# A change to a kernel

A Trainium2 kernel in Tile. Each change is traced through the code before it is run; then its result is given, and at the end why.

## The inputs

From the reference program:

~~~python
D_MODEL = 1024
BATCH = 1
SEQ = 1024
DEPTH = 1
CHUNK = 64
Q_BLOCK = 128
POOL_WIDTH = D_MODEL // 2
POOL_WINDOWS = (2, 4, 8, 16)
N_POOL_GROUPS = len(POOL_WINDOWS)
POOL_GROUP = POOL_WIDTH // N_POOL_GROUPS
SB_HEAD_DIM = 64
SB_HEADS = (D_MODEL // 2) // SB_HEAD_DIM
SB_WIDTH = SB_HEADS * SB_HEAD_DIM
IN_WIDTH = POOL_WIDTH + 3 * SB_WIDTH
N_BRANCHES = 2
D_FF = 4 * D_MODEL
RMS_EPS = 1e-6
kernel_name = "hybrid_pool_stickbreak_block"
_drawn_inputs = setup_inputs
def setup_inputs(seed: int = 0) -> dict:
    key = jax.random.key(seed)
    ks = jax.random.split(key, 20)
    f32 = jnp.float32
    nrm = lambda k, shape, fan_in: jax.random.normal(k, shape, f32) * (fan_in ** -0.5)
    gain = lambda k, n: 1.0 + 0.02 * jax.random.normal(k, (n,), f32)
    return {
        "x": jax.random.normal(ks[0], (BATCH, SEQ, D_MODEL), f32),
        "g_pre_mix": gain(ks[1], D_MODEL),
        "w_in": nrm(ks[2], (D_MODEL, IN_WIDTH), D_MODEL),
        "w_pool_mix": nrm(ks[3], (N_POOL_GROUPS, POOL_GROUP, POOL_GROUP), POOL_GROUP),
        "pool_scale": gain(ks[4], POOL_WIDTH),
        "w_br_pool": nrm(ks[5], (POOL_WIDTH, D_MODEL), POOL_WIDTH),
        "w_br_sb": nrm(ks[6], (SB_WIDTH, D_MODEL), SB_WIDTH),
        "w_gate": nrm(ks[7], (D_MODEL, N_BRANCHES * D_MODEL), D_MODEL),
        "b_gate": 0.01 * jax.random.normal(ks[8], (N_BRANCHES * D_MODEL,), f32),
        "w_out": nrm(ks[9], (D_MODEL, D_MODEL), D_MODEL),
        "g_post_mix": gain(ks[10], D_MODEL),
        "g_pre_mlp": gain(ks[11], D_MODEL),
        "w_up": nrm(ks[12], (D_MODEL, D_FF), D_MODEL),
        "w_down": nrm(ks[13], (D_FF, D_MODEL), D_FF),
        "g_post_mlp": gain(ks[14], D_MODEL),
    }
def setup_inputs(seed=0):
    import zlib
    import numpy as np
    out = dict(_drawn_inputs(seed))
    spreads = {}
    factors = {'g_pre_mix': 3.071,
     'pool_scale': 13.29,
     'b_gate': 23.428,
     'g_post_mix': 10.557,
     'g_pre_mlp': 37.414,
     'g_post_mlp': 60.537}
    for name, (base, spread) in spreads.items():
        noise = np.random.default_rng([zlib.crc32(name.encode()), seed]).standard_normal(out[name].shape)
        drawn = base * np.exp(spread * noise) if base else spread * noise
        out[name] = __import__('jax').numpy.asarray(drawn.astype(out[name].dtype))
    for name, factor in factors.items():
        out[name] = (out[name] * factor).astype(out[name].dtype)
    return out
~~~

## The kernel

This version passes the check below. Parts that the changes do not touch are left out, as marked.

~~~python
import contextlib
import itertools
import concourse.bass as bass
import concourse.tile as tile
from concourse import mybir
F32 = mybir.dt.float32
F32R = mybir.dt.float32r
BF16 = mybir.dt.bfloat16
AF = mybir.ActivationFunctionType
ALU = mybir.AluOpType
PSUM = bass.MemoryType.PSUM
DRAM = bass.MemoryType.DRAM
VS = 33
LAG = 4
ROWS = (7, 6, 5, 4, 3, 2, 1, 0)
WS = {7: 7.0, 6: 6.2, 5: 5.4, 4: 4.6, 3: 3.0, 2: 2.2, 1: 1.5, 0: 0.8}
P = 128
H = 512
NK = 8
EPS = 1e-6
TABLES = "natural_log_exp_and_others"
N_U, N_QK, N_V, N_G, N_BR, N_OUT, N_UP, N_DN = 4, 8, 4, 16, 8, 8, 32, 32
O_U = 0
O_QK = O_U + N_U
O_V = O_QK + N_QK
O_G = O_V + N_V
O_BR = O_G + N_G
O_OUT = O_BR + N_BR
O_UP = O_OUT + N_OUT
O_DN = O_UP + N_UP
N_W = O_DN + N_DN
V_PRE_MIX, V_POST_MIX, V_PRE_MLP, V_POST_MLP, V_PSC, V_BG, N_VEC = 0, 8, 16, 24, 32, 36, 52
class Block:
    def __init__(self, tc, x, w, wmix, vec, eye, eyeb, maskb, rcnt, out):
        self.tc, self.nc = tc, tc.nc
        self.x, self.w, self.wmix, self.vec, self.out = x, w, wmix, vec, out
        self.consts = (eye, rcnt)
        self.next_prep = 0
        self.prepped = {}
        self.side, self.side_at, self.steps = None, None, 0
        self.pin = False
        self.marks = []
    def prep(self, key, g, cols=None):
        nc = self.nc
        hi = self.wp.tile([P, 1024], F32R, name="whi", tag="whi", bufs=3)
        lo = self.wp.tile([P, 1024], F32R, name="wlo", tag="wlo", bufs=3)
        raw = self.wp.tile([P, 1024], F32, name="wraw", tag="wraw", bufs=2)
        cols = slice(0, 1024) if cols is None else cols
        nc.sync.dma_start(raw[:, cols], self.w[g][:, cols])
        nc.scalar.copy(hi[:, cols], raw[:, cols])
        self.last_lo = nc.vector.tensor_sub(lo[:, cols], raw[:, cols], hi[:, cols].bitcast(F32)).ins
        self.prepped[key] = (hi, lo)
    def weights(self, key, ahead=1):
        i = self.order_at[key]
        while self.next_prep <= min(i + ahead, len(self.order) - 1):
            self.prep(*self.order[self.next_prep])
            self.next_prep += 1
        return self.prepped[key]
    @staticmethod
    def pair(i):
        return i, i + 16
    def set_order(self, order):
        self.order = order
        self.order_at = {o[0]: i for i, o in enumerate(order)}
        assert len(self.order_at) == len(order)
    def mm3(self, ps, terms, first=True, last=True):
        nc = self.nc
        n = len(terms)
        for i, (wh, wl, rh, rl) in enumerate(terms):
            if self.pin and len(self.marks) >= LAG:
                with self.tc.issue_after(self.marks[-LAG].ins):
                    nc.tensor.matmul(ps, wh, rh, start=first and i == 0, stop=False)
            else:
                nc.tensor.matmul(ps, wh, rh, start=first and i == 0, stop=False)
            nc.tensor.matmul(ps, wh, rl, start=False, stop=False)
            self.last_mm = nc.tensor.matmul(ps, wl, rh, start=False, stop=last and i == n - 1).ins
    def dense_steps(self, ps, wt, rhs, c0=0, cn=H):
        wh, wl = wt
        rh, rl = rhs
        for k in range(NK):
            a, b, c = slice(k * P, k * P + P), slice(c0, c0 + cn), (k == 0, k == NK - 1)
            self.mm3(ps, [(wh[:, a], wl[:, a], rh[:, k, b], rl[:, k, b])], *c)
            self.tick()
            yield
    def dense(self, ps, wt, rhs, c0=0, cn=H):
        for _ in self.dense_steps(ps, wt, rhs, c0, cn):
            pass
    def beside(self, gen):
        self.side, self.steps = gen, 0
        self.side_at = next(gen, None)
    def tick(self):
        self.steps += 1
        while self.side_at is not None and self.steps >= self.side_at:
            self.side_at = next(self.side, None)
    def finish_side(self):
        while self.side_at is not None:
            self.side_at = next(self.side, None)
    def rstd(self, ms, pool, tmp, n=H, bufs=2, out=None, b=None):
        nc = self.nc
        y = out if out is not None else pool.tile([P, H], F32, name="ny", tag="ny", bufs=bufs)[:, :n]
        b = b if b is not None else pool.tile([P, H], F32, name="nb", tag=tmp[0], bufs=tmp[1])[:, :n]
# ... lines 102 to 111 left out
    def channel_sum(self, ps, acc, pool, tag, bufs):
        nc = self.nc
        hi, lo = (pool.tile([P, H], F32R, name=f"acc_{n}", tag=tag, bufs=bufs) for n in ("hi", "lo"))
        nc.scalar.copy(hi, acc)
        nc.vector.tensor_sub(lo, acc, hi.bitcast(F32))
        nc.tensor.matmul(ps, self.ones_r, hi, start=True, stop=False)
        nc.tensor.matmul(ps, self.ones_r, lo, start=False, stop=True)
    def build(self):
# ... lines 120 to 127 left out
        order += [(("out", 1, e), O_OUT + e, both) for e in range(8)]
        order += [(("up", i), O_UP + self.pair(i)[0]) for i in range(16)]
        self.set_order(order)
        cp = tc.alloc_tile_pool(name="const", bufs=1, side="left")
        self.wp = tc.alloc_tile_pool(name="weights", bufs=1, side="left")
        self.big = tc.alloc_tile_pool(name="big", bufs=1, side="left")
        dp = tc.alloc_tile_pool(name="scratch", bufs=1, space=DRAM)
        self.gscr = [dp.tile([P, 1024], F32, name=f"gscr{i}") for i in range(16)]
        self.yscr = [[dp.tile([P, 1024], F32R, name=f"yscr{i}_{j}") for j in range(2)] for i in range(4)]
        self.pscr = [[dp.tile([P, 4, H], F32, name=f"pscr{i}_{j}") for i in range(4)] for j in range(2)]
        self.ascr = [[dp.tile([P, 4, H], F32, name=f"ascr{f}_{h}") for h in range(2)] for f in range(8)]
        self.tscr = [dp.tile([P, 4, H], F32, name=f"tscr{f}") for f in range(4)]
        self.wscr = [[dp.tile([P, 4, 512], F32, name=f"wscr{n}_{q}") for q in range(4)] for n in range(4)]
        self.wsums = self.weight_sums()
        self.uscr = [dp.tile([P, 1024], F32, name=f"uscr{i}") for i in range(4)]
        self.qscr = [[dp.tile([P, 2, 1024], F32, name=f"qscr{i}_{j}") for j in range(4)] for i in range(2)]
        self.vscr = dp.tile([1 + P * NK, H], F32, name="vscr")
        self.sscr = [dp.tile([P, 1024], F32, name=f"sscr{t}") for t in range(NK)]
        self.bscr = [[dp.tile([P, H], F32, name=f"bscr{e}_{h}") for h in range(2)] for e in range(8)]
        self.xscr = [[dp.tile([P, H], F32, name=f"xscr{h}_{e}") for e in range(8)] for h in range(2)]
        self.vt = cp.tile([P, N_VEC], F32, name="vt")
        nc.scalar.preload_act_table_set(TABLES)
        self.ones_r = cp.tile([P, P], F32R, name="ones")
        self.ones = self.ones_r.bitcast(F32)
        self.pad = cp.tile([P, 8], F32, name="pad")
        self.eps = cp.tile([P, 1], F32, name="eps")
        nc.vector.memset(self.eps, EPS)
        self.gn = cp.tile([P, 32], F32, name="gn")
        self.eye = cp.tile([P, P], F32, name="eye")
        self.past = cp.tile([P, 1024], mybir.dt.uint8, name="past")
        self.rcnt = cp.tile([P, 16], F32, name="rcnt")
        self.rp = tc.alloc_tile_pool(name="row", bufs=1, side="left")
        self.rb = [self.rp.tile([P, H], F32, name=f"rb{h}") for h in range(2)]
        self.rcol = cp.tile([P, NK], F32, name="rcol")
        self.vlast = cp.tile([P, 8, NK], F32, name="vlast")
        edge = tc.alloc_tile_pool(name="edge", bufs=1, side="right")
        self.edge = edge.tile([P, 24], F32, name="edge")
        self.dps = tc.alloc_tile_pool(name="att_d", bufs=2, space=PSUM)
        self.zps = tc.alloc_tile_pool(name="att_z", bufs=1, space=PSUM)
        self.mx = tc.alloc_tile_pool(name="mx", bufs=1, side="right")
        self.turn = 0
        self.op7, self.sw, self.heads = {}, {}, {}
        self.phase_in()
# ... lines 171 to 177 left out
    def phase_in(self):
        tc, nc = self.tc, self.nc
        kw = dict(side="right", reuse_waits="tile")
        self.tops = tc.alloc_tile_pool(name="tops", bufs=1, side="right")
        early = {
            n: self.tops.tile([P, 4, H], F32, name=f"early_{n}", tag=n) for n in ("t2_hi", "t2_lo", "t4_hi", "t4_lo")
        }
        pa = tc.alloc_tile_pool(name="in_a", bufs=1, side="right")
        parts = {(h, k): pa.tile([P, 2, H], F32, name=f"x{h}_{k}") for h in range(2) for k in range(0, 6 + 2 * (h == 0), 2)}
        parts[1, 6] = self.mx.tile([P, 2, H], F32, name="x1_6", tag="m3")
        xs = [[parts[h, k - k % 2][:, k % 2, :] for k in range(NK)] for h in range(2)]
        mean = early["t2_lo"][:, 0, :P]
        nc.vector.memset(mean, 1.0 / 1024.0)
        nc.vector.tensor_copy(self.ones_r, mean)
        def load(h, k, n):
            nc.sync.dma_start(parts[h, k - k % 2][:, k % 2 : k % 2 + n, :], self.x[h][:, k : k + n, :])
        us = []
        for g in range(3):
            if g < 2:
                raw = self.wp.tile([P, 1024], F32, name="wraw", tag="wraw", bufs=2)
            else:
                raw = early["t2_hi"][:, 0:2, :].rearrange("p k n -> p (k n)")
            us.append((
                raw,
                self.wp.tile([P, 1024], F32R, name="whi", tag="whi", bufs=3),
                self.wp.tile([P, 1024], F32R, name="wlo", tag="wlo", bufs=3),
# ... lines 204 to 206 left out
        def load_w(eng, g, a, b):
            return eng.dma_start(us[g][0][:, a:b], self.w[O_U + g][:, a:b])
        for g in range(3):
            load_w(nc.gpsimd, g, 0, 256)
        load(0, 0, 1)
        nc.sync.dma_start(self.vt, self.vec)
        nc.vector.tensor_scalar(out=self.gn, in0=self.vt[:, 0:32], scalar1=-0.5, scalar2=None, op0=ALU.mult)
        load(0, 1, 1)
        load_w(nc.sync, 0, 256, 512)
        load(0, 2, 1)
        load_w(nc.sync, 1, 256, 512)
        load_w(nc.sync, 2, 256, 512)
        load(0, 3, 1)
        load_w(nc.sync, 0, 512, 1024)
        load(0, 4, 2)
        load_w(nc.sync, 1, 512, 1024)
        load_w(nc.sync, 2, 512, 1024)
        load(0, 6, 2)
        for a, b in ((0, 256), (256, 512), (512, 1024)):
            for raw, hi, lo in us:
                nc.scalar.copy(hi[:, a:b], raw[:, a:b])
                nc.vector.tensor_sub(lo[:, a:b], raw[:, a:b], hi[:, a:b].bitcast(F32))
        for k in range(0, NK, 2):
            load(1, k, 2)
        for t, src in zip((self.eye, self.rcnt), self.consts):
            nc.sync.dma_start(t, src)
        nc.gpsimd.memset(self.pad, 0.0)
        nc.gpsimd.dma_start(self.vscr[0:1, :].rearrange("o (p n) -> (o p) n", p=P), self.pad[:, 0:4])
        nc.gpsimd.memset(self.vlast, 0.0)
        past = early["t2_hi"][:, 2:4, :].rearrange("p k n -> p (k n)")
# ... lines 237 to 244 left out
        idle = self.zps.tile([P, H], F32, name="idle", tag="o", bufs=1)
# ... lines 246 to 250 left out
        for h in range(2):
            hi = self.big.tile([P, NK, H], F32R, name=f"hT_hi{h}", tag=f"big_hi{h}")
            lo = self.big.tile([P, NK, H], F32R, name=f"hT_lo{h}", tag=f"big_lo{h}")
            hT.append((hi, lo))
            for k in range(NK):
                g = self.gn[:, k : k + 1]
                nc.scalar.activation(hi[:, k, :], xs[h][k], AF.Copy, scale=g)
# ... lines 258 to 260 left out
                )
            for k in range(NK):
                sq = next(squares) if k else accs[h]
                nc.scalar.activation(sq, xs[h][k], AF.Square)
                if k:
                    nc.vector.tensor_add(accs[h], accs[h], sq)
        def stats(h):
            ms = self.zps.tile([P, H], F32, name="ms", tag="o", bufs=1)
            nc.tensor.matmul(ms, self.ones, accs[h], start=True, stop=True)
            self.rstd(ms, None, None, out=self.rb[h], b=early["t4_hi"][:, 2 + h, :])
        def columns(h):
            rt = self.zps.tile([P, H], F32, name="rt", tag="o", bufs=1)
            for j in range(4):
                nc.tensor.transpose(rt[:, j * P : j * P + P], self.rb[h][:, j * P : j * P + P], self.eye)
            nc.vector.tensor_copy(
                self.rcol[:, 4 * h : 4 * h + 4].rearrange("p (j o) -> p j o", o=1),
                rt.rearrange("p (j o) -> p j o", o=P)[:, :, 0:1],
            )
        def evac():
            self.turn += 1
            return self.mx.tile([P, H], F32, name="ev", tag=f"m{self.turn % 3}")
        def u_out(g, ps):
            for h, d in ps:
                s = evac()
                nc.vector.tensor_mul(s, d, self.rb[h])
                nc.gpsimd.dma_start(self.uscr[g][:, h * H : h * H + H], s)
        d2 = [self.dps.tile([P, H], F32, name="du", tag="d") for _ in range(2)]
        zu = [self.zps.tile([P, H], F32, name="zu", tag="z", bufs=3) for _ in range(3)]
        zu.append(self.zps.tile([P, H], F32, name="zu", tag="at", bufs=2))
        dst = [d2, zu[:2], zu[2:]]
        gens = [self.dense_steps(dst[g][0], self.weights(("u", g), 0), hT[0]) for g in range(3)]
        for k in range(NK):
            for g in gens:
                next(g)
        for g in gens:
            next(g, None)
        def stats_side():
            yield 2
            stats(0)
            yield 14
            stats(1)
        for g in range(3):
# ... lines 303 to 306 left out
        for g in range(3):
            u_out(g, list(enumerate(dst[g])))
        vw = [None] * 4
        def v_weights(m):
            raw = self.wp.tile([P, 1024], F32, name="wraw", tag="wraw", bufs=2)
            j, k = m // 2, 2 * (m % 2)
            for grp in range(2):
                nc.sync.dma_start(
                    raw.rearrange("p (k g n) -> p k g n", k=2, g=2)[:, :, grp, :],
                    self.w[O_V + 2 * grp + j][:, k * 256 : k * 256 + 512].rearrange("p (k n) -> p k n", k=2),
                )
            vw[m] = self.split_weights(raw, self.wp, "w", 3)
        for h in range(2):
            d = self.dps.tile([P, H], F32, name="du", tag="d")
            self.dense(d, self.weights(("u", 3), 0), hT[h])
            if h == 0:
                v_weights(0)
            u_out(3, [(h, d)])
        for h in range(2):
            columns(h)
        x00, x01, x10, x11 = (xs[h][i : i + 4] for h in range(2) for i in (0, 4))
        def normed(h, k):
            nc.vector.scalar_tensor_tensor(
                out=xs[h][k], in0=xs[h][k], scalar=self.gn[:, k : k + 1], in1=self.rb[h],
                op0=ALU.mult, op1=ALU.mult,
            )
        def v_out(h, j, d):
            t = 4 * h + j
            s = evac()
            nc.scalar.activation(s, d, AF.Copy, scale=self.rcol[:, t : t + 1])
            nc.gpsimd.dma_start(self.vscr[1 + t * P : 1 + t * P + P, :], s)
        def v_steps(h, order, banks):
            for m in order:
                wh, wl = vw[m]
                for j in range(4):
                    for i in range(2):
                        k = 2 * m + i
                        a, c = slice(j * P, j * P + P), slice(i * H, i * H + H)
                        self.mm3(
                            banks[j], [(hT[h][0][:, k, a], hT[h][1][:, k, a], wh[:, c], wl[:, c])],
                            m == order[0] and i == 0, m == order[-1] and i == 1,
                        )
                    if m == order[-1]:
                        v_out(h, j, banks[j])
                yield
        banks = [self.zps.tile([P, H], F32, name="dv", tag=t, bufs=n) for t, n in (("z", 3),) * 3 + (("at", 2),)]
        gen = v_steps(0, (0, 1, 2, 3), banks)
        v_weights(1)
        for m in range(4):
            if m < 2:
                v_weights(2 + m)
            next(gen)
            for k in range(2 * m, 2 * m + 2):
                normed(0, k)
        next(gen, None)
        b = [self.big.tile([P, NK, H], F32R, name=f"h_{n}0", tag=f"big_{n}0") for n in ("hi", "lo")]
        self.operand("b11", b, 0)
        self.operand("b21", b, 4)
        for k in range(NK):
            self.fill_operand(("b11", "b21")[k // 4], k % 4, xs[0][k])
        for n in ("t2", "t3", "t4"):
            self.operand(n, [self.tops.tile([P, 4, H], F32R, name=f"h{n}_{i}", tag=f"{n}_{i}") for i in ("hi", "lo")])
        self.sw_pools = [self.tops, None]
        banks = [self.dps.tile([P, H], F32, name="dv", tag="d") for _ in range(2)]
        banks += [self.zps.tile([P, H], F32, name="dv", tag=t, bufs=n) for t, n in (("z", 3), ("at", 2))]
        gen = v_steps(1, (1, 2, 3, 0), banks)
        self.raws = itertools.cycle(range(3))
        first = self.sw_weights(0)
        for m in range(4):
            next(gen)
            if m == 0:
                v_weights(0)
            else:
                next(first)
            k = m
            normed(1, k)
            normed(1, 4 + k)
            t2, t3, t4 = (evac() for _ in range(3))
            nc.vector.tensor_sub(t3, x11[k], x10[k])
            nc.vector.scalar_tensor_tensor(
                out=t2, in0=x00[k], scalar=-1.0, in1=t3, op0=ALU.mult, op1=ALU.subtract
            )
            nc.vector.scalar_tensor_tensor(
                out=t4, in0=t2, scalar=-1.0, in1=x01[k], op0=ALU.mult, op1=ALU.subtract
            )
            nc.vector.tensor_sub(x10[k], x00[k], x10[k])
            for n, t in (("t2", t2), ("t3", t3), ("t4", t4)):
                self.fill_operand(n, k, t)
        next(gen, None)
        for g in range(8):
            nc.gpsimd.dma_start(
                self.vlast[64:128, g, :], self.vscr[P : P * NK + 1 : P, 64 * g : 64 * g + 64].rearrange("i d -> d i")
            )
        self.run(first)
        b = [self.big.tile([P, NK, H], F32R, name=f"h_{n}1", tag=f"big_{n}1") for n in ("hi", "lo")]
        self.operand("b22", b, 0)
        self.operand("t1", b, 4)
        for k in range(4):
            self.fill_operand("t1", k, x10[k])
        for k in range(4):
            self.fill_operand("b22", k, x11[k])
        pa.release()
    PAIRS = [("q", 0), ("k", 0), ("q", 1), ("k", 1)] + [("g", i) for i in range(8)]
    def sw_granules(self, n):
        a = O_QK if n == 0 else O_G + 4 * (n - 1)
        return a, a + (4 if n == 0 else 8)
    def sw_weights(self, i):
        nc = self.nc
        n, e = i // 4, i % 4
        raw = []
        for g in self.sw_granules(n):
            if next(self.raws) < 2 or self.sw_pools[1] is None:
                t = self.wp.tile([P, 1024], F32, name="wraw", tag="wraw", bufs=2)
            else:
                t = self.sw_pools[1].tile([P, 1024], F32, name="wrawx", tag="wrawx")
            nc.sync.dma_start(t, self.w[g + e])
            raw.append(t)
        r1, r2 = raw
        a11, a12, a21, a22 = r1[:, :512], r1[:, 512:], r2[:, :512], r2[:, 512:]
        w = self.sw[i] = {}
        w["a1"] = self.split_weights(r1, self.wp, "w", 3)
        yield
        pool = self.sw_pools[i % 2]
        w["a22"] = self.split_weights(a22, pool, f"a{i % 2}", 1, 512)
        nc.vector.tensor_add(a22, a21, a22)
        yield
        nc.vector.tensor_add(a21, a11, a21)
        nc.vector.tensor_add(a11, a11, a22)
        nc.vector.tensor_add(a12, a12, a11)
        yield
        w["sb"] = self.split_weights(r1, pool, f"s{i % 2}", 1)
        yield
        w["sa"] = self.split_weights(r2, self.wp, "w", 3)
    def staged(self, shape, dt, name):
        self.turn += 1
        return self.mx.tile(shape, dt, name=name, tag=f"m{self.turn % 4}")
    def result(self, kind, f, h, t, sign):
        nc = self.nc
        c = slice(h * H, h * H + H)
        if kind == "g":
            nc.scalar.activation(t, t, AF.Sigmoid, bias=self.vt[:, V_BG + f : V_BG + f + 1], scale=sign)
            return nc.gpsimd.dma_start(self.gscr[f][:, c], t)
        sc = sign * (0.125 if kind == "q" else 1.0)
        e = self.staged([P, 2, H], F32R, f"{kind}s")
        nc.scalar.activation(e[:, 0, :], t, AF.Copy, scale=sc)
        nc.vector.scalar_tensor_tensor(
            out=e[:, 1, :], in0=t, scalar=sc, in1=e[:, 0, :].bitcast(F32), op0=ALU.mult, op1=ALU.subtract
        )
        return nc.gpsimd.dma_start(self.qscr[kind == "k"][f][:, :, c], e.bitcast(F32))
    def later(self):
        nc = self.nc
        for t in range(NK):
            pair = self.staged([P, 2, H], F32, "vpair")
            for j in range(2):
                nc.sync.dma_start(pair[:, j, :], self.vscr[t * P + j : t * P + j + P, :])
            yield
            e = pair[:, 0, :]
            nc.vector.tensor_sub(e, e, pair[:, 1, :])
            e = e.rearrange("p (h x) -> p h x", h=8)
            v = self.staged([P, 8, P], F32R, "vs")
            nc.scalar.copy(v[:, :, 0:64], e)
            nc.vector.tensor_sub(v[:, :, 64:128], e, v[:, :, 0:64].bitcast(F32))
            nc.gpsimd.dma_start(self.sscr[t], v.rearrange("p h x -> p (h x)").bitcast(F32))
            yield
        def whole(n, dt=F32, name="ps"):
            return self.mx.tile([P, 1024], dt, name=name, tag=f"m{n}")
        wm = whole(0)[:, :512].rearrange("p (g n) -> p g n", g=4)
        nc.sync.dma_start(wm, self.wmix)
        wmh, wml = (self.rp.tile([P, 4, P], F32R, name=f"wm{n}", tag=f"rb{n}") for n in range(2))
        nc.scalar.copy(wmh, wm)
        nc.vector.tensor_sub(wml, wm, wmh.bitcast(F32))
        yield
        for g in range(4):
            u = whole(0, name="u")
            nc.sync.dma_start(u, self.uscr[g])
            yield
            cur, n = u, 0
            for i in range(g + 1):
                sh = 1 << i
                n = 1 + i % 2
                nxt = whole(n, name="win")
                nc.vector.tensor_add(nxt[:, sh:], cur[:, sh:], cur[:, : 1024 - sh])
                nc.vector.tensor_copy(nxt[:, :sh], cur[:, :sh])
                cur = nxt
                yield
            w = 1 << (g + 1)
            nc.vector.scalar_tensor_tensor(
                out=cur[:, w:], in0=cur[:, w:], scalar=1.0 / w, in1=u[:, w:], op0=ALU.mult, op1=ALU.subtract
            )
            nc.vector.tensor_mul(cur[:, :w], cur[:, :w], self.rcnt[:, :w])
            nc.vector.tensor_sub(cur[:, :w], cur[:, :w], u[:, :w])
            yield
            sc = self.vt[:, V_PSC + g : V_PSC + g + 1]
            ph, pq = whole(3 - n, F32R, "ph"), whole(3, F32R, "pq")
            nc.scalar.copy(ph, cur)
            nc.vector.tensor_sub(pq, cur, ph.bitcast(F32))
            yield
            for h in range(2):
                c = slice(h * H, h * H + H)
                d = self.zps.tile([P, H], F32, name="dm", tag="o", bufs=1)
                self.mm3(d, [(wmh[:, g, :], wml[:, g, :], ph[:, c], pq[:, c])])
                nc.scalar.activation(cur[:, c].bitcast(F32R), d, AF.Copy, scale=sc)
                nc.vector.scalar_tensor_tensor(
                    out=u[:, c].bitcast(F32R), in0=d, scalar=sc, in1=cur[:, c], op0=ALU.mult, op1=ALU.subtract
                )
                yield
            for t, scr in zip((cur, u), self.yscr[g]):
                nc.gpsimd.dma_start(scr.bitcast(F32), t)
    def run(self, gen):
        for _ in gen:
            pass
    def phase_project(self):
        tc, nc = self.tc, self.nc
        pw = tc.alloc_tile_pool(name="sw", bufs=1, side="right", reuse_waits="tile")
        self.sw_pools[1] = pw
        def part(name):
            return pw.tile([P, H], F32, name=name, tag=name, bufs=1 + (name == "u"))
        banks = itertools.cycle([(self.dps, "d", 2), (self.zps, "at", 2), (self.zps, "z", 3)])
        bg = self.later()
        nxt = iter(())
        def product(w, at, name):
            pool, tag, n = next(banks)
            d = pool.tile([P, H], F32, name="sw", tag=tag, bufs=n)
            self.half(d, w, at, name)
            next(nxt, None)
            if i > 0:
                next(bg, None)
            return d
        for i, (kind, f1) in enumerate(self.PAIRS):
            f2 = f1 + (8 if kind == "g" else 2)
            w = self.sw[i]
            nxt = self.sw_weights(i + 1) if i + 1 < len(self.PAIRS) else iter(())
            u, c11, v, c22 = (part(n) for n in ("u", "c11", "v", "c22"))
            nc.scalar.copy(u, product(w["a1"], 0, "b11"))
            nc.vector.tensor_add(c11, u, product(w["a1"], 512, "b21"))
            done = self.result(kind, f1, 0, c11, 1.0)
            for _ in range(3):
                with tc.issue_after(done.ins):
                    next(self.wsums, None)
            nc.vector.tensor_add(u, u, product(w["sb"], 0, "t2"))
            nc.vector.tensor_add(v, u, product(w["sa"], 0, "t3"))
            d = product(w["sa"], 512, "t1")
            nc.vector.tensor_add(c22, v, d)
            nc.vector.tensor_add(u, u, d)
            self.result(kind, f2, 1, c22, -1.0)
            nc.vector.tensor_add(v, v, product(w["a22"], 0, "t4"))
            self.result(kind, f2, 0, v, -1.0)
            nc.vector.tensor_add(u, u, product(w["sb"], 512, "b22"))
            self.result(kind, f1, 1, u, 1.0)
        self.run(bg)
        self.v = [
            self.big.tile([P, 4, 8, P], F32R, name=f"v{i}", tag=f"big_{n}1") for i, n in enumerate(("hi", "lo"))
        ]
        self.y = [self.big.tile([P, 4, 1024], F32R, name=f"y{n}", tag=f"big_{n}0") for n in ("hi", "lo")]
        for i in range(4):
            for t, scr in zip(self.y, self.yscr[i]):
                nc.gpsimd.dma_start(t[:, i, :].bitcast(F32), scr.bitcast(F32))
        for h in range(2):
            self.load_head(h, 0, self.mx)
        pw.release()
        self.tops.release()
        for t in range(NK):
            nc.sync.dma_start(
                self.v[t // 4][:, t % 4].rearrange("p h x -> p (h x)").bitcast(F32), self.sscr[t]
            )
    def load_head(self, h, g, pool=None):
        nc = self.nc
        if pool is None:
            qq = self.qp.tile([P, 2, H], F32R, name="qq", tag="qq", bufs=3)
            k = self.qp.tile([P, 1024], F32R, name="kk", tag="kk", bufs=2)
        else:
            qq = pool.tile([P, 2, H], F32R, name="qq", tag=f"m{2 * h}")
            k = pool.tile([P, 1024], F32R, name="kk", tag=f"m{2 * h + 1}")
        c = slice(g * H, g * H + H)
        b = slice(64 * (h % 2), 64 * (h % 2) + 64)
        sq, sk = (self.qscr[i][h // 2][b] for i in range(2))
        for n in range(2):
            p = slice(64 * n, 64 * n + 64)
            nc.sync.dma_start(qq[p, 0, :].bitcast(F32), sq[:, n, c])
            nc.sync.dma_start(qq[p, 1, :].bitcast(F32), sq[:, 1 - n, c])
            nc.sync.dma_start(k[p, : c.stop].bitcast(F32), sk[:, n, : c.stop])
        self.heads[(h, g)] = (qq, k)
    def att_scores(self, h, i):
        nc = self.nc
        qq, k = self.heads[(h, i // 4)]
        w = (i + 1) * P
        j = i % 4
        tl = self.tp.tile([P, (j + 5) * P], F32, name="T", tag=f"T{j}", bufs=2)
        tt = slice(j * P, j * P + P)
        past = self.past[:, 1024 - w :]
        low = min(H, w - 2 * P) if w > H else 0
        for c, n in ((low, w - low), (0, low)):
            if n == 0:
                continue
            top = c == low
            cols = slice(c, c + max(256, n))
            z = self.zps.tile([P, H], F32, name="z", tag="z", bufs=3)
            zz = z[:, : max(256, n)]
            m = nc.tensor.matmul(zz, qq[:, 0, tt], k[:, cols], start=True, stop=False)
            if top:
                self.marks.append(m)
            nc.tensor.matmul(zz, qq[:, 1, tt], k[:, cols], start=False, stop=True)
            f = tl[:, c : c + n]
            self.after = nc.scalar.activation(f, z[:, :n], AF.Sigmoid, scale=-1.0)
            nc.vector.tensor_tensor_scan(
                f[:, ::-1], f[:, ::-1], past[:, c : c + n][:, ::-1], 1.0 if top else tl[:, c + n : c + n + 1],
                ALU.mult, ALU.max,
            )
        return tl
    def att_steps(self, h, g, a):
        nc = self.nc
        o = self.zps.tile([P, H], F32, name="o", tag="o", bufs=1)
        for s in range(4 * g + 4):
            r0 = max(0, s - 4 * g)
            at = self.zps.tile([P, H], F32, name="at", tag="at", bufs=2)
            hi = self.tp.tile([P, H], F32R, name="ahi", tag="ahi", bufs=2)
            lo = self.tp.tile([P, H], F32R, name="alo", tag="alo", bufs=2)
# ... lines 624 to 634 left out
            self.pending = (h, g, s, o, hi, lo, c0)
            yield
    def att_products(self):
        nc = self.nc
# ... lines 639 to 652 left out
        if h % 2 == 0:
            self.oT = self.sp.tile([P, H], F32, name="oT", tag="oT", bufs=2)
        for c in (0, 256):
            u = self.sp.tile([P, 256], F32, name="ou", tag="ou", bufs=1)
# ... lines 657 to 664 left out
        if h % 2:
            oh, ol = (self.op.tile([P, H], F32R, name=f"o{n}{p}", tag=f"o{n}{p}") for n in "hl")
# ... lines 667 to 669 left out
    def pump(self, share):
        self.credit += share
        while self.credit >= 1.0 and self.queue:
            self.credit -= 1.0
            self.advance()
        if not self.queue:
            self.credit = 0.0
    def advance(self):
        item = self.queue[0]
        next(item[0])
        item[1] -= 1
        if item[1] == 0:
            self.run(item[0])
            self.queue.pop(0)
    def staged_in(self, src):
        t = self.gp.tile([P, H], F32, name="gt", tag="gt", bufs=4)
        self.nc.gpsimd.dma_start(t, src)
        return t
    def job_pool(self, e, h):
        nc = self.nc
        wh, wl = self.weights(("bp", e))
        c = slice(h * H, h * H + H)
        d = self.bank()
        t = self.staged_in(self.gscr[e][:, c])
        for k in range(4):
            a = slice(k * P, k * P + P)
            self.mm3(d, [(wh[:, a], wl[:, a], self.y[0][:, k, c], self.y[1][:, k, c])], k == 0, k == 3)
            yield
        nc.vector.tensor_mul(t, t, d)
        nc.gpsimd.dma_start(self.bscr[e][h], t)
    def job_merge(self, e, h):
# ... lines 701 to 705 left out
        for k in range(4):
            a = slice((4 + k) * P, (5 + k) * P)
            oh, ol = self.oo[(k, h)]
            self.mm3(d, [(wh[:, a], wl[:, a], oh, ol)], k == 0, k == 3)
            yield
        nc.vector.tensor_mul(t, t, d)
        nc.vector.tensor_add(t, t, q)
        if h not in self.mg:
            self.mg[h] = [
                self.big.tile([P, NK, H], F32R, name=f"mg_{n}{h}", tag=f"big_{n}{h}") for n in ("hi", "lo")
# ... lines 716 to 719 left out
    def mix_out(self, mix, e, d, acc, first, pool, tag):
        nc = self.nc
        nc.scalar.copy(mix[e], d)
        sq = acc if first else pool.tile([P, H], F32, name="sq", tag=tag, bufs=2)
        nc.scalar.activation(sq, d, AF.Square)
        if not first:
            nc.vector.tensor_add(acc, acc, sq)
    def job_out(self, e):
        if e == 0:
            self.mix0 = []
            for i in range(4):
                t = self.mx.tile([P, 2, H], F32, name=f"mix0_{i}", tag=f"m{i}")
                self.mix0 += [t[:, 0, :], t[:, 1, :]]
            self.rb = [self.rp.tile([P, H], F32, name=f"rb{h}", tag=f"rb{h}") for h in range(2)]
        wt = self.weights(("out", 0, e))
        d = self.bank()
        yield from self.dense_steps(d, wt, self.mg[0])
        self.mix_out(self.mix0, e, d, self.rb[0], e == 0, self.sp, "sq")
    def phase_attention(self):
        tc, nc = self.tc, self.nc
        kw = dict(side="right", reuse_waits="tile")
        self.op = tc.alloc_tile_pool(name="oo", bufs=1, **kw)
        self.gp = tc.alloc_tile_pool(name="gt", bufs=1, **kw)
        self.qp = tc.alloc_tile_pool(name="qk", bufs=1, **kw)
        self.tp = tc.alloc_tile_pool(name="att", bufs=1, **kw)
        self.sp = tc.alloc_tile_pool(name="att_s", bufs=1, **kw)
        self.oo, self.mg = {}, {}
        self.bank = lambda: self.dps.tile([P, H], F32, name="dbr", tag="d")
# ... lines 748 to 796 left out
    def bank(self):
        self.banks += 1
        pool, n = (self.dps, 2) if self.banks % 7 < 2 else (self.ps, 5)
        return pool.tile([P, H], F32, name="d", tag="d", bufs=n)
    def phase_post(self):
        tc, nc = self.tc, self.nc
        self.ps = tc.alloc_tile_pool(name="ps", bufs=5, space=PSUM, reuse_waits="tile")
        self.banks = 1
        self.ps.tile([P, H], F32, name="ms", tag="ms", bufs=1)
# ... lines 806 to 811 left out
        self.hp = tc.alloc_tile_pool(name="h2", bufs=1, side="right", reuse_waits="tile")
        self.sum0 = tc.alloc_tile_pool(name="sum0", bufs=1, side="right", reuse_waits="tile")
        ch = tc.alloc_tile_pool(name="chain", bufs=1, side="right", reuse_waits="tile")
        self.ch = ch
        self.op7 = {}
        mix1 = [ch.tile([P, 4, H], F32, name=f"mix1_{i}") for i in range(2)]
# ... lines 818 to 820 left out
        acc = ch.tile([P, H], F32, name="acc", bufs=1)
# ... lines 822 to 832 left out
    def operand(self, name, t=None, at=0):
        if t is None:
            t = [self.hp.tile([P, 4, H], F32R, name=f"{name}_{n}") for n in ("hi", "lo")]
        self.op7[name] = tuple(x[:, at : at + 4, :] for x in t)
    def fill_operand(self, name, k, src):
        nc = self.nc
        hi, lo = (x[:, k, :] for x in self.op7[name])
        nc.scalar.copy(hi, src)
        return nc.vector.tensor_sub(lo, src, hi.bitcast(F32)).ins
    def chain(self, ch, h, mix, acc):
        nc = self.nc
        xr = []
        for i, n in enumerate(("hi", "lo")):
            t = self.hp.tile([P, 4, H], F32, name=f"xr{h}_{n}", tag=f"t4_{n}")
            for j in range(2):
                nc.sync.dma_start(t[:, 2 * j : 2 * j + 2, :], self.x[h][:, 4 * i + 2 * j : 4 * i + 2 * j + 2, :])
            xr += [t[:, j, :] for j in range(4)]
        tmp = self.hp.tile([P, 4, H], F32, name=f"tmp{h}", tag="t3_hi")
        yield 3
        ms = self.ps.tile([P, H], F32, name="ms", tag="ms", bufs=1)
        if h == 0:
# ... lines 854 to 857 left out
        acc2 = ch.tile([P, H], F32, name="acc2", bufs=1)
        for e in range(8):
            yield 6 + 3 * e
            m = mix[e]
            with self.tc.issue_after(self.last_lo) if h else contextlib.nullcontext():
# ... lines 863 to 870 left out
            if e:
                nc.vector.tensor_add(acc2, acc2, sq)
        yield 28
        ms = self.ps.tile([P, H], F32, name="ms", tag="ms", bufs=1)
        if h == 0:
# ... lines 876 to 879 left out
        def norm(e):
            m = mix[e]
            nc.vector.scalar_tensor_tensor(
                out=m, in0=m, scalar=self.gn[:, V_PRE_MLP + e : V_PRE_MLP + e + 1], in1=self.rb[h],
                op0=ALU.mult, op1=ALU.mult,
            )
            return m
        t = [self.big.tile([P, NK, H], F32R, name=f"b{h}_{n}", tag=f"big_{n}{h}") for n in ("hi", "lo")]
        if h == 0:
# ... lines 889 to 891 left out
            for e in range(8):
                yield 35 + 3 * e
                with self.tc.issue_after(done[-2]) if e > 1 else contextlib.nullcontext():
                    m = norm(e)
# ... lines 896 to 899 left out
        for c in ("t2", "t3", "t4"):
            self.operand(c, [self.hp.tile([P, 4, H], F32R, name=f"{c}_{n}", tag=f"{c}_{n}") for n in ("hi", "lo")])
        for k in range(4):
            yield 36 + 14 * k
            b11, b21 = self.xb[0][k], self.xb[0][4 + k]
            b12, b22 = norm(k), norm(4 + k)
# ... lines 906 to 908 left out
            nc.vector.tensor_add(b22, b22, b11)
            yield 42 + 14 * k
            self.fill_operand("t2", k, b22)
            self.fill_operand("t3", k, b12)
            yield 46 + 14 * k
            nc.vector.tensor_sub(b21, b21, b22)
            self.fill_operand("t1", k, b11)
            self.fill_operand("t4", k, b21)
    def half(self, ps, wt, at, name, start=True, stop=True):
        wh, wl = wt
        oh, ol = self.op7[name]
        for k in range(4):
            a = slice(at + k * P, at + k * P + P)
            self.mm3(ps, [(wh[:, a], wl[:, a], oh[:, k, :], ol[:, k, :])], start and k == 0, stop and k == 3)
            self.tick()
    def pair_raw(self, i):
        raw = []
        big = self.big.tile([P, 4, 1024], F32, name="braw", tag="big_lo0") if i % 2 else None
        for j, f in enumerate(self.pair(i)):
            t = big[:, j, :] if i % 2 else self.wp.tile([P, 1024], F32, name="wraw", tag="wraw", bufs=2)
            self.nc.sync.dma_start(t, self.w[O_UP + f])
            raw += [t[:, :512], t[:, 512:]]
        return raw
    def split_weights(self, src, pool, tag, bufs, room=1024):
        nc = self.nc
        n = src.shape[-1]
        hi = pool.tile([P, room], F32R, name=f"{tag}hi", tag=f"{tag}hi", bufs=bufs)[:, :n]
        lo = pool.tile([P, room], F32R, name=f"{tag}lo", tag=f"{tag}lo", bufs=bufs)[:, :n]
        nc.scalar.copy(hi, src)
        nc.vector.tensor_sub(lo, src, hi.bitcast(F32))
        return hi, lo
    def pair_b(self, raw, sums, *where):
        nc = self.nc
        a11, a12, a21, a22 = raw
        s2, s4 = sums[:, :512], sums[:, 512:]
        nc.vector.tensor_add(s2, a21, a22)
        nc.vector.tensor_add(s2, a11, s2)
        nc.vector.tensor_add(s4, a12, s2)
        return self.split_weights(sums, *where)
    def pair_a(self, raw, sums, *where):
        nc = self.nc
        a11, a12, a21, a22 = raw
        nc.vector.tensor_add(sums[:, :512], a11, a21)
        nc.vector.tensor_add(sums[:, 512:], a21, a22)
        return self.split_weights(sums, *where)
    def pair_weights(self, i):
        raw = self.pair_raw(i)
        sums = [self.sum0.tile([P, 1024], F32, name="sums", tag="sums", bufs=2) for _ in range(2)]
        return {
            "sb": self.pair_b(raw, sums[0], self.mp, "s", 2),
            "sa": self.pair_a(raw, sums[1], self.wp, "w", 3),
            "a22": self.split_weights(raw[3], self.wp, "w", 3),
        }
    def phase_mlp(self):
        tc, nc = self.tc, self.nc
        def act_out(f, h, t, src):
            nc.scalar.activation(t, src, AF.Relu)
            nc.scalar.activation(t, t, AF.Square)
            nc.gpsimd.dma_start(self.ascr[f // 4][h][:, f % 4, :], t)
        for n, (i, j) in enumerate([(0, 0), (1, 0), (0, 1), (1, 1)] + [(i, j) for i in range(2, 16) for j in range(2)]):
# ... lines 969 to 971 left out
            t = self.ch.tile([P, H], F32, name="p1", tag="p1", bufs=3)
            nc.scalar.copy(t, d)
            nc.sync.dma_start(self.pscr[j][i // 4][:, i % 4, :], t)
            if n == 29:
                raw = self.pair_raw(0)
                sums = [self.sum0.tile([P, 1024], F32, name="sums", tag="sums", bufs=2) for _ in range(2)]
                nxt = {"sb": self.pair_b(raw, sums[0], self.wp, "w", 3)}
        nxt["a22"] = self.split_weights(raw[3], self.wp, "w", 3)
        nxt["sa"] = self.pair_a(raw, sums[1], self.wp, "w", 3)
        self.finish_side()
        self.ch.release()
        self.mp = mp = tc.alloc_tile_pool(name="up", bufs=1, side="right", reuse_waits="tile")
        def buf(name):
            return mp.tile([P, H], F32, name=name, tag="a", bufs=8)
        def quarter(i):
            if i == 16:
                return None
            t = self.mx.tile([P, 2, H], F32, name="u", tag=f"m{i % 4}")
            t = [t[:, 0, :], t[:, 1, :]]
            for j in range(2):
                nc.sync.dma_start(t[j], self.pscr[j][i // 4][:, i % 4, :])
            return t
        ps = quarter(0)
        for i in range(16):
            w = nxt
            if i < 15:
                nxt = self.pair_weights(i + 1)
            f1, f2 = self.pair(i)
            def product(wt, at, name):
                d = self.bank()
                self.half(d, wt, at, name)
                return d
# ... lines 1004 to 1023 left out
        self.hp.release()
        self.mx.release()
        self.down()
        self.ps.release()
        self.dps.release()
    def dn_w(self, i, j, q):
        c = 2 * j + q // 2
        g = self.w[O_DN + 8 * c + 4 * i : O_DN + 8 * c + 4 * i + 4]
        return g[:, :, 512 * (q % 2) : 512 * (q % 2) + 512].rearrange("e p n -> p e n")
    def weight_sums(self):
# ... lines 1034 to 1037 left out
        ):
            for q in range(4):
# ... lines 1040 to 1042 left out
                else:
                    self.nc.gpsimd.dma_start(out[q], a)
                yield
    def down(self):
        tc, nc = self.tc, self.nc
        mp = tc.alloc_tile_pool(name="mlp", bufs=1, side="right", reuse_waits="tile")
        slots = []
        for n in ("hi0", "lo0", "hi1", "lo1"):
            t = self.big.tile([P, 2, 2048], F32, name=f"slots_{n}", tag=f"big_{n}")
            slots.append((t[:, 0, :].rearrange("p (e n) -> p e n", e=4), t[:, 1, :].rearrange("p (k n) -> p k n", k=4)))
        pairs = [mp.tile([P, 2, H], F32, name=f"ff0_{e}") for e in range(4)]
        ff = [[pairs[e // 2][:, e % 2, :] for e in range(8)], [mp.tile([P, H], F32, name=f"ff1_{e}") for e in range(8)]]
        accs = [mp.tile([P, H], F32, name=f"acc{h}") for h in range(2)]
        for tag, n in (("r", 4), ("xr", 3)):
            mp.tile([P, H], F32, name=tag, tag=tag, bufs=n)
        turn = itertools.count()
        def after(i):
            return tc.issue_after(i) if i else contextlib.nullcontext()
        loaded = [None]
        def load_in(out, src):
            with after(loaded[0]):
                loaded[0] = nc.sync.dma_start(out, src).ins
        def ext_b(src, u):
            pool, tag = ((self.wp, "wraw"), (mp, "ext_b"))[next(turn) % 2]
            t = pool.tile([P, 1024], F32, name="ext_b", tag=tag, bufs=2).rearrange("p (k n) -> p k n", k=2)
            load_in(t, src[u // 2][:, 2 * (u % 2) : 2 * (u % 2) + 2, :])
            return t
        def split(w, b, last):
# ... lines 1071 to 1073 left out
            for src, pool, tag, bufs, shape in ((w, *wpool, "p (e n) -> p e n"), (b, *bpool, "p (k n) -> p k n")):
                n = src.shape[1]
                hi, lo = (
                    pool.tile([P, 1024], F32R, name=f"{tag}{c}", tag=f"{tag}{c}", bufs=bufs).rearrange(shape, **{shape[3]: n})
# ... lines 1078 to 1086 left out
        def sub(out, a, b, op=nc.vector.tensor_sub):
            with after(last_split[1]):
                op(out, a, b)
# ... lines 1090 to 1092 left out
        def slot(u):
            return slots[u // 2][1][:, 2 * (u % 2) : 2 * (u % 2) + 2, :]
        def first(u):
            load_in(slot(u), b11[u // 2][:, 2 * (u % 2) : 2 * (u % 2) + 2, :])
            return slot(u)
        def change(op, src):
            def f(u):
                sub(slot(u), slot(u), ext_b(src, u), op)
                return slot(u)
            return f
        def minus(u):
            t = ext_b(b21, u)
            sub(t, t, slot(u))
            return t
        def operands(f, u):
            w, b = sources[f]
            t = slots[u // 2][0]
            if u % 2 == 0:
                load_in(t, w[u // 2])
            return split(t[:, :, 256 * (u % 2) : 256 * (u % 2) + 256], b(u), (f, u) == steps[-1])
# ... lines 1113 to 1127 left out
        def total(h, e):
            first = sums[h] == 0
            sums[h] += 1
            sq = accs[h] if first else mp.tile([P, H], F32, name="sq", tag="r", bufs=4)
            nc.scalar.activation(sq, ff[h][e], AF.Square)
            if sums[h] == 8:
                last[h] = sq
            elif not first:
                nc.vector.tensor_add(accs[h], accs[h], sq)
        def e1(e, d):
            nc.scalar.copy(ff[0][e], d)
        def e5(e, d):
            nc.vector.tensor_add(ff[1][e], ff[0][e], d)
        def e7(e, d):
            nc.vector.tensor_sub(ff[0][4 + e], d, ff[0][e])
            nc.vector.tensor_sub(ff[1][4 + e], d, ff[1][e])
        def e6(e, d):
            nc.vector.tensor_sub(ff[1][e], ff[1][e], d)
            nc.vector.tensor_add(ff[0][4 + e], ff[0][4 + e], d)
            nc.vector.tensor_add(ff[1][4 + e], ff[1][4 + e], d)
            total(1, 4 + e)
        def e3(e, d):
            nc.vector.tensor_add(ff[1][e], ff[1][e], d)
            total(1, e)
        def e4(e, d):
            nc.vector.tensor_add(ff[0][4 + e], ff[0][4 + e], d)
            total(0, 4 + e)
        def e2(e, d):
            nc.vector.tensor_add(ff[0][e], ff[0][e], d)
        def residual(h, e):
            t = mp.tile([P, H], F32, name="xr", tag="xr", bufs=3)
            nc.gpsimd.dma_start(t, self.xscr[h][e])
            return t
        def norm(h, x1, gap, c=slice(0, H), behind=(None, None), last_part=False):
            at = gap
            yield at
            ms = self.ps.tile([P, H], F32, name="ms", tag="ms", bufs=1)[:, c]
            if h == 0:
# ... lines 1166 to 1175 left out
            for d, x in zip(sums_pe, x1 or ()):
                with after(done):
                    nc.tensor.matmul(d, self.eye, x[:, c], start=True, stop=False)
            nxt = None if x1 else residual(h, 0)
            for e in range(8):
                at += gap
                yield at
                if x1:
                    x = x1[e][:, c]
                else:
                    x, nxt = nxt, residual(h, e + 1) if e < 7 else None
                t = ff[h][e][:, c]
                if last_part:
# ... lines 1189 to 1200 left out
                if not last_part:
                    nc.sync.dma_start(self.out[h, e][:, c], t)
                elif e < n_pe:
                    (nc.scalar if e + 1 == n_pe else nc.sync).dma_start(self.out[h, e][:, c], t)
                elif e == 7:
                    nc.sync.dma_start(self.out[h, 6:8, :, c].rearrange("e p n -> p e n"), pairs[3][:, :, c])
        def last_tokens(c, ops, side):
            n = c.stop - c.start
            squares = []
            def gain(e):
                f = ff[0][e][:, c]
                nc.scalar.activation(f, f, AF.Copy, scale=self.gn[:, V_POST_MLP + e : V_POST_MLP + e + 1])
            for e in range(4):
# ... lines 1214 to 1222 left out
                sq = mp.tile([P, H], F32, name="sq", tag="r", bufs=4)[:, :n]
# ... lines 1224 to 1270 left out
def _layout(inputs):
# ... lines 1272 to 1274 left out
    def tiles(w, n):
        k, e = w.shape
        return w.reshape(k // P, P, e // n, n).transpose(2, 1, 0, 3).reshape(e // n, P, -1)
    w_in = a["w_in"]
# ... lines 1279 to 1287 left out
    vec = np.concatenate([a[n].reshape(-1, P).T for n in names], 1)
    x = a["x"].reshape(2, H, NK, P).transpose(0, 3, 2, 1)
    eye = np.eye(P, dtype=np.float32)
    mask = np.triu(np.full((P, P), -1e30, np.float32))
# ... lines 1292 to 1297 left out
def kernel(**inputs):
# ... lines 1299 to 1302 left out
    args = {
        n: nc.dram_tensor(n, t.shape, mybir.dt.from_np(t.dtype), kind="ExternalInput").ap() for n, t in arrays.items()
    }
    args["out"] = nc.dram_tensor("out", (2, 8, P, H), F32, kind="ExternalOutput").ap()
# ... lines 1307 to 1311 left out
~~~

## The check

Each version is built for the chip and then run in the instruction-level simulator with its race detector on. The run must end, and the outputs must be finite and agree with the reference within bounds. A version can fail by a data race, a semaphore race, a deadlock, NaN or inf, wrong values, a read of memory that it has not written, or a refusal by the build. The simulator fills memory that was never written with NaN and refuses most reads of bytes that still belong to an earlier tile. Tile gives a tile its slot at its first write; tiles of one tag take their slots in the order in which the code first writes them, while other ready work may be reordered; a deadlock over slots is found when the kernel is built.

## Change 1, to the kernel above

~~~diff
--- before.py
+++ after.py
@@ -455,13 +455,18 @@
         return nc.gpsimd.dma_start(self.qscr[kind == "k"][f][:, :, c], e.bitcast(F32))
     def later(self):
         nc = self.nc
+        def pair(t):
+            p = self.staged([P, 2, H], F32, "vpair")
+            for j in range(2):
+                nc.sync.dma_start(p[:, j, :], self.vscr[t * P + j : t * P + j + P, :])
+            return p
+        nxt = pair(0)
+        yield
         for t in range(NK):
-            pair = self.staged([P, 2, H], F32, "vpair")
-            for j in range(2):
-                nc.sync.dma_start(pair[:, j, :], self.vscr[t * P + j : t * P + j + P, :])
+            p, nxt = nxt, pair(t + 1) if t + 1 < NK else None
             yield
-            e = pair[:, 0, :]
-            nc.vector.tensor_sub(e, e, pair[:, 1, :])
+            e = p[:, 0, :]
+            nc.vector.tensor_sub(e, e, p[:, 1, :])
             e = e.rearrange("p (h x) -> p h x", h=8)
             v = self.staged([P, 8, P], F32R, "vs")
             nc.scalar.copy(v[:, :, 0:64], e)
@@ -479,6 +484,8 @@
         for g in range(4):
             u = whole(0, name="u")
             nc.sync.dma_start(u, self.uscr[g])
+            yield
+            yield
             yield
             cur, n = u, 0
             for i in range(g + 1):
~~~

### Trace

1. The diff, hunk by hunk.
 - Hunk 1, in `later`: a helper `pair(t)` stages a `[P, 2, H]` tile through `self.staged` and issues two `nc.sync.dma_start` loads from `self.vscr`. `pair(0)` is called before the loop, followed by a new `yield`. Inside the loop, `pair(t + 1)` is staged before the `yield` that precedes the use of `p`. It touches pool `mx`, tags `m0` to `m3`, and `self.turn`.
 - Hunk 2, in `later`: two more `yield`s after `nc.sync.dma_start(u, self.uscr[g])`. They touch no memory and only move later steps to later products.

2. Bounds and shapes of the loads.
 `pair(t)` reads rows `t * P + j` to `t * P + j + P` of `vscr`, which has `1 + P * NK` = 1025 rows. For t = 0 the rows are 0..127 and 1..128; for t = 3, 384..511 and 385..512; for t = 7, 896..1023 and 897..1024. The guard `if t + 1 < NK` makes `nxt` None at t = 7, so no row past 1024 is read. Row 0 comes from `self.pad`, and the others from `v_out`, all before `phase_project`. These reads stay inside written memory.

3. Operands.
 `p` has the shape and dtype of the former `pair`, and `e = p[:, 0, :]` is used as before. The local function `pair` inside `later` shadows nothing there, since the class method is reached as `self.pair`. The name `p` is bound in the loop before any use. The instructions are legal SBUF operations.

4. What the tags allow.
 `staged` runs `self.turn += 1` and returns `self.mx.tile(..., tag=f"m{self.turn % 4}")`. `self.mx` is allocated with `bufs=1`, so each of the four tags has one slot. A tile staged n calls after another shares its slot when n is a multiple of 4. The later tile can take the slot only after every accessor of the earlier one has finished. Question: does any staged tile now fall four calls after a tile that feeds its own first write? The call order has to be counted.

5. Who calls `staged` during `later`.
 `product` runs `next(bg, None)` only when `i > 0`, once per product, after that product's matmuls. Each trip has seven products. `result` calls `staged` for the kinds "q" and "k" only, which are i = 0 to 3 in `PAIRS`. In each trip the `result` calls come after products 2, 5, 6 and 7. The printed `sw_weights` and `split_weights` do not change `self.turn`. `self.wsums` is advanced after product 2; part of `weight_sums` is left out, and what it shows is GpSimd DMA into `out[q]`, with no staging visible.

6. The old order, for comparison, at i = 1, with P = vpair, V = vs, R = result.
 Product 1 gives P0 and product 2 gives V0, then R; product 3 P1, product 4 V1, product 5 P2, then R; product 6 V2, then R; product 7 P3, then R. The distances from P to its V are 1, 1 and 2. P3 to V3, across into i = 2, is also 2. No V lands on its own P's slot.

7. The new order at i = 1, with T the turn of the first call.
 - Product 1: `pair(0)` stages P0 at T, then the new yield.
 - Product 2: t = 0 stages P1 at T+1 and yields. Then `self.result(kind, f1, 0, c11, 1.0)`, with kind "k", stages R at T+2.
 - Product 3: the generator resumes at `e = p[:, 0, :]`, with p = P0, and stages V0 at T+3.
 - Product 4: t = 1, with p = P1, stages P2 at T+4.
 - Product 5: the generator resumes with p = P1 and stages V1 at T+5.

8. Test of each pair so far.
 V0 at T+3 is three calls after P0, so its slot differs from the slot of its source. P2 at T+4 shares P0's slot. P0's readers are the subtraction, the ScalarE copy into V0 and the subtraction into `v[:, :, 64:128]`, and none needs P2. V0's slot, T+3, has no unfinished tile that needs P2, so P2's loads only have to be held until P0 is released. That one closes.
 V1 at T+5 is exactly four calls after P1 at T+1, whatever T is. Both have the tag `m{(T+1) % 4}`, a single slot.

9. Following V1.
 V1's first write is `nc.scalar.copy(v[:, :, 0:64], e)`, where `e` is a view of `p[:, 0, :]`, that is P1. V1 takes its slot at that write, so the copy must wait until P1 is released. P1's release waits for all of its accessors, and the copy itself is one of them, as is `nc.vector.tensor_sub(v[:, :, 64:128], e, ...)`, which reads both `e` and V1. The instruction that needs the slot therefore reads the tile that holds it.

10. Can reordering undo it?
 The in-place `nc.vector.tensor_sub(e, e, p[:, 1, :])` may run early, but the copy cannot precede its own completion. Moving the other work does not help either, since the cycle is between one tile's release and that tile's own reader. Rotating T changes which of `m0` to `m3` is involved and leaves the distance of four intact. Could the slot be taken from P1 early, giving a bad read instead? The release depends on every accessor, so the slot is not handed over while the copy is outstanding.

11. The rest of the rotation, briefly.
 After V1 comes R at T+6, product 6 stages P3 at T+7, then R at T+8, product 7 stages V2 at T+9, then R. P2 at T+4 to V2 is a distance of five. P3 at T+7 comes before R at T+10 and, in i = 2, V3, so other collisions depend on the same counting. The first one is already certain.

12. Hunk 2.
 The generator is drained by `self.run(bg)` at the end, so the extra eight steps cannot leave work undone. `u` is on `m0` through `whole(0)`, while q/k results end with i = 3. The longer life of `u` moves slot waits but changes no data. Any further slot contention there would be met only after the V1 cycle.

13. Weighing.
 Loads, bounds and operands close. The decisive fact is the fixed distance of four calls between P1 and V1 through `staged`, with one `result` call, V0 and P2 between them, on one-slot tags. The ScalarE copy waits for the slot of its own source. This holds on every schedule, and a cycle over slots is found when the kernel is built. The forecast is a deadlock, subject only to the hidden part of `weight_sums` not changing `self.turn`.

Verdict before the run: it deadlocks (chance of passing: 4 in 100).

### Result

The version deadlocked.

~~~text
DeadlockException: Deadlock detected!
Tile ks_1322 (needed by I-1323, InstActivation from kernel.py::451) is waiting for a slot of tag 'm1' of pool 'mx' (bufs=1); all of that tag's slots are held by vpair_1273.
Tile vs_1295 (needed by I-1296, InstTensorCopy from kernel.py::472) is waiting for a slot of tag 'm2' of pool 'mx' (bufs=1); all of that tag's slots are held by vpair_1223.
Tile v_1351 (needed by I-1451, InstTensorTensor from kernel.py::554) is waiting for a slot of tag 'v' (without tag= or offset=, a tile's tag is its name) of pool 'sw' (bufs=1); all of that tag's slots are held by v_1178.
Tile vpair_1374 (needed by I-1375, InstDMACopy from kernel.py::461) is waiting for a slot of tag 'm0' of pool 'mx' (bufs=1); all of that tag's slots are held by vpair_1318.
Tile v0_2882 (needed by I-2912, InstDMACopy from kernel.py::576) is waiting for a slot of tag 'big_hi1' of pool 'big' (bufs=1); all of that tag's slots are held by h_hi1_1008.
Tile sw_1625 (needed by I-1626, InstMatmult from kernel.py::74) is waiting for a slot of tag 'at' of pool 'att_z' (bufs=2); all of that tag's slots are held by sw_1478, sw_1553.
Tile c11_1523 (needed by I-1571, InstTensorTensor from kernel.py::548) is waiting for a slot of tag 'c11' (without tag= or offset=, a tile's tag is its name) of pool 'sw' (bufs=1); all of that tag's slots are held by c11_1350.
Tile sw_1650 (needed by I-1651, InstMatmult from kernel.py::74) is waiting for a slot of tag 'z' of pool 'att_z' (bufs=3); all of that tag's slots are held by sw_1429, sw_1501, sw_1579.
Tile sw_1668 (needed by I-1669, InstMatmult from kernel.py::74) is waiting for a slot of tag 'd' of pool 'att_d' (bufs=2); all of that tag's slots are held by sw_1452, sw_1601.
Tile vs_1492 (needed by I-1493, InstTensorCopy from kernel.py::472) is waiting for a slot of tag 'm3' of pool 'mx' (bufs=1); all of that tag's slots are held by vpair_1425.
[cut]
~~~

## Trying a fix

Steps 8 and 9 found this cycle: vs_1295 is V1, waiting at I-1296 for 'm2', held by its own source vpair_1223, P1. With T on m1, P2 is vpair_1273. A repair can keep prefetched pairs off the slots that V and R take.

~~~diff
--- before.py
+++ after.py
@@ -440,5 +440,5 @@
     def staged(self, shape, dt, name):
         self.turn += 1
-        return self.mx.tile(shape, dt, name=name, tag=f"m{self.turn % 4}")
+        return self.mx.tile(shape, dt, name=name, tag=f"m{2 + self.turn % 2}")
     def result(self, kind, f, h, t, sign):
         nc = self.nc
@@ -457,5 +457,5 @@
         nc = self.nc
         def pair(t):
-            p = self.staged([P, 2, H], F32, "vpair")
+            p = self.mx.tile([P, 2, H], F32, name="vpair", tag=f"m{t % 2}")
             for j in range(2):
                 nc.sync.dma_start(p[:, j, :], self.vscr[t * P + j : t * P + j + P, :])
~~~

Pairs alternate m0 and m1, so pair(t + 1) waits only for pair t - 1, whose readers come earlier in the code. V and R alternate m2 and m3, each behind finished code. The first u takes m0 at step 19 of the generator, in trip 3, whose remaining results use only m2 and m3; windows start at step 22, after them. No tag grows. The remaining risk is a use of staged in left-out lines, which is small. Chance of passing: 93 in 100.

The patched version passed the check.

The pass confirms that fixed pair slots, with V and R on the other two, remove the cycle; the patched version was not run on a chip. The patch cures the fault for the check and keeps the prefetch and the added yields. It gives up the four-slot rotation: vs and result tiles now share two slots, and vpair has two. The run tested neither edit alone, nor the yields before the windows alone.

## Why change 1 failed

Tile gives a tile its slot at its first write, and the slot is free only after every accessor of its holder, as the slot rule and the message show. A copy must therefore not write a tile on the one slot of its source. Before the change, a V followed its own P by one or two calls, so the rotation over four tags kept them apart.

On a chip. The build stops while the instructions are being ordered, so no program exists and nothing reaches a chip.

The trace in hindsight. Step 9 decided it, with the count of steps 7 and 8. Step 11 left later collisions uncounted; by the same count P5 falls at T+14 and V5 at T+18, again four calls apart. Step 13 made the result subject to the unseen part of `weight_sums`; the printed tags agree with its not changing `self.turn` up to there. Step 12's extra yields were not reached by a run of the failing version; the patched version keeps them and passes.

To carry over. When a prefetch is added to tiles that draw tags from a shared rotating counter, recount the calls between each source tile and the tile first written from it. With one slot per tag, a distance equal to a multiple of the rotation length makes the copy wait for its own source.
